# A change to a kernel

A Trainium2 kernel in raw Bass. Each change is traced through the code before it is run; then its result is given, and at the end why.

## The inputs

From the reference program:

~~~python
D_MODEL = 1024
BATCH = 1
SEQ = 1024
DEPTH = 1
DEC_BATCH = 8
DEC_SEQ = 4
PAST_LEN = 2048
PAGE_SIZE = 128
HEAD_DIM = 64
A_HEADS = 8
A_WIDTH = A_HEADS * HEAD_DIM
B_HEADS = 8
B_KV_HEADS = 2
B_GROUP = B_HEADS // B_KV_HEADS
B_WIDTH = B_HEADS * HEAD_DIM
B_KV_WIDTH = B_KV_HEADS * HEAD_DIM
MIX_WIDTH = A_WIDTH + B_WIDTH
DECAY_LORA = 64
ICLR_LORA = 64
GATE_LORA = 128
SHIFT_W = 3 * A_WIDTH + DECAY_LORA + ICLR_LORA + GATE_LORA
IN_W = SHIFT_W + B_WIDTH + 2 * B_KV_WIDTH
WINDOW = 128
ATTN_BLOCK = 128
N_GROUPS = 4
EXPERTS_PER_GROUP = 4
N_EXPERTS = N_GROUPS * EXPERTS_PER_GROUP
TOP_K_INNER = 2
EXPERT_FF = 512
MOE_BLOCK = 128
RMS_EPS = 1e-6
LNX_EPS = 64e-5
DECAY_OFFSET = 0.5
kernel_name = "hymba_rwkv7_swa_sink_hiermoe_step"
~~~

The reference program's inputs, by name, type and shape:

~~~text
x_prompt: float32 [1, 1024, 1024]
x_sample: float32 [8, 4, 1024]
state_rwkv: float32 [1, 8, 8, 64, 64]
state_shift: float32 [1, 8, 1792]
cache_win_k: float32 [1, 8, 128, 2, 64]
cache_win_v: float32 [1, 8, 128, 2, 64]
norm_mix_g: float32 [1, 1024]
w_in: float32 [1, 1024, 2560]
mu_shift: float32 [1, 1792]
w_decay0: float32 [1, 512]
w_decay_up: float32 [1, 64, 512]
w_iclr0: float32 [1, 512]
w_iclr_up: float32 [1, 64, 512]
w_gate_up: float32 [1, 128, 512]
k_k: float32 [1, 512]
k_a: float32 [1, 512]
r_k: float32 [1, 8, 64]
lnx_g: float32 [1, 512]
lnx_b: float32 [1, 512]
attn_sink: float32 [1, 8]
attn_norm_g: float32 [1, 512]
w_out: float32 [1, 1024, 1024]
norm_ffn_g: float32 [1, 1024]
w_route_group: float32 [1, 1024, 4]
b_route_group: float32 [1, 4]
w_route_expert: float32 [1, 1024, 16]
b_route_expert: float32 [1, 16]
w_exp_gate: float32 [1, 16, 1024, 512]
w_exp_up: float32 [1, 16, 1024, 512]
w_exp_down: float32 [1, 16, 512, 1024]
norm_final_g: float32 [1024]
~~~

## The kernel

This version passes the check below. Parts that the changes do not touch are left out, as marked.

~~~python
import numpy as np
import concourse.bass as bass
from concourse import mybir
from contextlib import ExitStack
F32 = mybir.dt.float32
I32 = mybir.dt.int32
U8 = mybir.dt.uint8
ALU = mybir.AluOpType
ACT = mybir.ActivationFunctionType
AX = mybir.AxisListType
P = 128
D = 1024
KB = D // P
SEQ = 1024
# ... lines 15 to 29 left out
HP = AH // 2
# ... lines 31 to 47 left out
LV = 6
CH = 64
NC = SEQ // CH
NB_ = 2
JB = NT // NB_
DECAY = float(np.exp(-0.5))
RMS_EPS, LNX_EPS = 1e-6, 64e-5
LOG_EXP = "natural_log_exp_and_others"
SRC_BLOCK = [14, 15, 16, 17, 4, 5, 6, 7, 0, 1, 2, 3, 8, 9, 10, 11, 18, 19, 12, 13]
Q_, KK_, VV_, LORA, GD = 0, 16, 17, 18, 19
K_, R_, V_ = (lambda hp: 4 + hp), (lambda hp: 8 + hp), (lambda hp: 12 + hp)
ORDER = [KK_, VV_, 0, 1, 2, 3, LORA] + [f(hp) for hp in range(HP) for f in (K_, V_, R_)] + [GD]
THIRDS = [(0, 0), (1, 0), (0, 1), (1, 1), (0, 2), (1, 2)] + [(n, g) for n in range(2, 20) for g in range(3)]
ARENA = 20 * W + KB * W + HP * W1 + 15504
SEMS = """vecs_in shift_in x0 x1 x2 x3 sumsq ms_ok std_ok h_ok hT_ps hT_ok vec_ps vec_ok w0 w1 w2 p_ps p_ok
# ... lines 63 to 69 stand in the diff
ln_ok fs_pe fs_dve fs_act f_mean f_yc f_sq f_var f_std f_gate f_sc f_mx wo_in x2_in g_in g_ps g_x2 g_lt g_lt_ok g_lg
h2o0 h2o1 hot hot_ps i_ok n_rounds
t1_ok smp4_ok lg_ok
xa_ps xa_ok xb_ps xb_ok gu_ps sl_ok ac_ok ya_ps yo_act yo_dve yst0 yst1 wd0 wd1 passed s_ok dve_r xg0 xg1 xq0 xq1
fin xs_in fo_out fn_act fn_dve """
SORT_W = 4 * NE + 2 * NE + 1
def constants():
    i = np.arange(P)
    ident = np.eye(P)
    head_ones = (i[:, None] // HD == i[None, :] // HD) * 1.0
    strict = (i[:, None] < i[None, :]) * 1.0
    r, k = i % CH, np.arange(CH)
    m64 = np.concatenate([r[:, None] < k[None, :], r[:, None] <= k[None, :]], axis=1) * 1.0
    eye64 = np.tile(np.eye(HD), (2, 1))
# ... lines 84 to 87 left out
    table = np.concatenate([ident, head_ones, head_ones / HD, strict, m64, eye64, ones, iota, tokid, tokid <= TOK, TOK + i[:, None] + 1, 4 * (TOK + P + i[:, None] % 32 + 1), i[:, None] // 32 - 4, i[:, None] % 32 == np.arange(32)[None, :]], axis=1)
    levels = []
    for lv in range(LV):
        m = 1 << lv
        low = (k[:, None] // (2 * m) == k[None, :] // (2 * m)) & (k[:, None] % (2 * m) >= m) & (k[None, :] % (2 * m) < m)
        levels += [np.tile(low, (2, 1)), np.tile(low.T, (2, 1))]
# ... lines 94 to 117 left out
TABLE = ["ident", "head_ones", "head_mean", "strict", "m64", "eye64", "ones", "iota", "tokid", "valid", "spareA", "spareB", "quarter", "stack"]
TABLE_W = dict(ident=P, head_ones=P, head_mean=P, strict=P, m64=P, eye64=HD, ones=P, iota=CAP, tokid=NT + 1, valid=NT + 1, spareA=1, spareB=1, quarter=1, stack=32)
VECS = ["norm_mix_g", "mu_shift", "w_decay0", "w_iclr0", "k_k", "k_a", "r_k", "lnx_g", "lnx_b", "attn_norm_g", "norm_ffn_g"]
VEC_ROWS = [8, 14, 4, 4, 4, 4, 4, 4, 4, 4, 8]
def program(nc, i, o):
    ctx = ExitStack()
    with ctx:
# ... lines 125 to 129 left out
        at, T = 0, {}
        for n in TABLE:
            T[n] = table[:, at:at + TABLE_W[n]]
            at += TABLE_W[n]
        ident = T["ident"]
        level = sb("level", [P, 2 * LV * CH], U8)
# ... lines 136 to 166 left out
        levelf = part(KN0 + P, 2 * LV * CH)
# ... lines 168 to 175 left out
        NBT = [part(a + W1, SEQ) for a in kn]
# ... lines 177 to 203 left out
        D_ = {}
        for n, a in (("Vt", C0), ("Bt", C0 + 1024), ("ZG", C0 + 2048), ("TT", C0 + 4096), ("LB", WR0), ("LK", WR0 + 2048), ("M", WR0 + 4096)):
            D_[n] = part(a, 2048 if n in ("ZG", "LB", "LK", "M") else 1024)
        assert C0 + 5120 <= WR0
        Kt = pT[:, LORA, 0:1024].rearrange("p (b j c) -> p b j c", b=NB_, j=JB)
        Vt, Bt = (D_[n].rearrange("p (b j c) -> p b j c", b=NB_, j=JB) for n in ("Vt", "Bt"))
        ZG, M, LB, LK = (D_[n].rearrange("p (b u j c) -> p b u j c", b=NB_, u=2, j=JB) for n in ("ZG", "M", "LB", "LK"))
        TT = D_["TT"].rearrange("p (b h t) -> p b h t", b=NB_, h=2 * JB)
        TLU = D_["M"].rearrange("p (b a h t) -> p b a h t", b=NB_, a=2, h=2 * JB)
        TL, U = TLU[:, :, 0], TLU[:, :, 1]
        so1 = sb("so1", [HD, P])
        Sout = [part(C0 + 5120, P)[0:HD], so1[:, :], D_["TT"][0:HD, 0:P], D_["TT"][0:HD, P:2 * P]]
# ... lines 216 to 314 left out
        for n, k in (("stackP", 32), ("key", 16), ("above", 16), ("t32", 32), ("cp", 16), ("capE", 16), ("ct", 18),
# ... lines 316 to 340 left out
        ps = ctx.enter_context(nc.psum_tensor("ps", [P, 8, 512], F32))
# ... lines 342 to 359 left out
        def row(h):
            return slice(h % 2 * HD, (h % 2 + 1) * HD)
        def chunk(c):
            return slice(c * CH, (c + 1) * CH)
        def nth(hp, b, lv, levels):
            return NB_ * levels * hp + NB_ * (lv - 1) + b + 1
        def z_of(hp):
            return pT[:, K_(hp), 1:1 + SEQ]
# ... lines 368 to 380 left out
        def _(sp):
# ... lines 382 to 432 left out
            for gp in range(GRP // 2):
                sp.dma_start(sinkb[:, 4 * gp:4 * gp + 4].rearrange("p (v n) -> p v n", v=BKV), i["attn_sink"].rearrange("o (v g n) -> o g v n", v=BKV, n=2)[:, gp].to_broadcast([P, BKV, 2])).then_inc(s["bias_in"], 16)
            for kv in range(BKV):
                sp.dma_start(sinks[:, kv:kv + 1], sink[kv * GRP:(kv + 1) * GRP][:, None, None].to_broadcast([GRP, NS, 1])).then_inc(s["bias_in"], 16)
# ... lines 437 to 441 left out
            for n, (dst, src) in enumerate((("cache_win_k_sample", "cache_win_k"), ("cache_win_v_sample", "cache_win_v"))):
                flat = lambda ap: ap[0].rearrange("b t v d -> b t (v d)")
                sp.dma_start(flat(o[dst])[:, 0:WIN - DT, :], flat(i[src])[:, DT:, :]).then_inc(s["win_out"], 16)
                sp.dma_start(flat(o[dst])[:, WIN - DT:, :], kvnew[:, n * P:(n + 1) * P]).then_inc(s["win_out"], 16)
# ... lines 446 to 463 left out
            sp.wait_ge(s["scaled"], 2 * HP)
# ... lines 465 to 490 left out
            sp.wait_ge(s["ryl_ok"], NB_ * HP)
# ... lines 492 to 502 left out
            sp.dma_start(gffn, i["norm_ffn_g"].to_broadcast([P, D])).then_inc(s["g_in"], 16)
# ... lines 504 to 506 left out
            sp.dma_start(rbias[:, 0:NG], i["b_route_group"].to_broadcast([P, NG])).then_inc(s["g_in"], 16)
            sp.dma_start(rbias[:, NG:NG + NE], i["b_route_expert"].to_broadcast([P, NE])).then_inc(s["g_in"], 16)
# ... lines 509 to 519 left out
            sp.dma_start(gfin, i["norm_final_g"][None, :].to_broadcast([P, D])).then_inc(s["shift_in"], 16)
# ... lines 521 to 598 left out
        def piece(p):
            return slice(p * 512, (p + 1) * 512)
# ... lines 601 to 606 left out
        def _(pe):
# ... lines 608 to 642 left out
            def lora(hp):
                c = slice(hp * P, (hp + 1) * P)
# ... lines 645 to 659 left out
            def kk_norm(hp):
                pe.wait_ge(s["kk_sq"], hp + 1)
                pe.wait_ge(s["gates_ok"], 2 * hp + 2)
                for g, (a, m) in enumerate(G3B):
                    last = pe.matmul(ps[:, 2 + g, 0:m], T["head_ones"], tD[:, a:a + m], start=True, stop=True)
                last.then_inc(s["kk_ps"], 1)
            def bonus(hp):
                pe.wait_ge(s["bonus_in"], hp + 1)
                for g, (a, m) in enumerate(G3B):
                    last = pe.matmul(ps[:, 5 + g, 0:m], T["head_ones"], tB[:, a:a + m], start=True, stop=True)
# ... lines 670 to 735 left out
            def s_scores(kv):
                r = slice(kv * HD, (kv + 1) * HD)
# ... lines 738 to 755 left out
            def s_out():
                pe.wait_ge(s["sa_act"], 7)
                for kv in range(BKV):
                    r = slice(kv * HD, (kv + 1) * HD)
# ... lines 760 to 802 left out
            QUAD = ((0, 0), (1, 1), (0, 1), (1, 0))
            SQUARE = ((0, 0), (1, 0), (0, 1), (1, 1))
            SWAP = ((0, 0), (0, 1), (1, 1), (1, 0))
            def r_turn(hp, b):
                m = 2 * hp + b
                if m == 0:
                    pe.wait_ge(s["scaled"], 2)
# ... lines 810 to 814 left out
                for n, src in enumerate((v_of(hp), z_of(hp), KBT[hp], NBT[hp])):
                    for j in range(JB):
                        last = pe.transpose(ps[:, 4 * b + n, j * P:(j + 1) * P], src[:, (JB * b + j) * P:(JB * b + j + 1) * P], ident)
                    last.then_inc(s["rt_ps"], 1)
            def r_left(hp, b):
                m = 2 * hp + b
                for n, L in enumerate((NBT, KBT)):
                    pe.wait_ge(s["rt_act"], 3 * m + 2 * n + 1)
                    pe.wait_ge(s["rt_dve"], m + 1)
                    for j in range(JB):
                        for e, u in QUAD:
                            ct = chunk(2 * (JB * b + j) + e)
# ... lines 827 to 843 stand in the diff
                                         start=True, stop=True)
                last.then_inc(s["rg_ps"], 1)
# ... lines 846 to 852 stand in the diff
                    for e, u in SQUARE:
                        last = pe.matmul(ps[row(e ^ u), 4 * b + u, j * CH:(j + 1) * CH], LB[row(e), b, u, j, 0:CH], TL[row(e), b, JB * u + j, :],
                                         start=True, stop=True)
                last.then_inc(s["ru_ps"], 1)
            def r_x(hp, b, lv):
                pe.wait_ge(s["ru_ok"], nth(hp, b, lv, LV - 1))
                pe.wait_ge(s["tr_own"], nth(hp, b, lv, LV - 1))
                pe.wait_ge(s["tr_ok"], nth(hp, b, lv, LV - 1))
                for j in range(JB):
                    for e, u in SWAP:
                        r, h = row(e ^ u), JB * u + j
                        last = pe.matmul(ps[row(e), 4 * b + u, (JB + j) * CH:(JB + j + 1) * CH], TT[r, b, h, :], U[r, b, h, :], start=True, stop=True)
                last.then_inc(s["rx_ps"], 1)
            def r_xt(hp, b):
                pe.wait_ge(s["ru_ok"], nth(hp, b, LV - 1, LV - 1))
                pe.wait_ge(s["tr_own"], nth(hp, b, LV - 1, LV - 1))
                pe.wait_ge(s["tr_ok"], nth(hp, b, LV - 1, LV - 1))
                for h in range(2 * JB):
                    for e in range(2):
                        last = pe.matmul(ps[row(e), 4 * b + 2, h * CH:(h + 1) * CH], U[row(e), b, h, :], TT[row(e), b, h, :], start=True, stop=True)
                last.then_inc(s["rxt_ps"], 1)
            def r_m(hp, b):
                m = 2 * hp + b
                pe.wait_ge(s["rg_ok"], m + 1)
                pe.wait_ge(s["rxt_ok"], m + 1)
                for j in range(JB):
                    for e, u in SWAP:
                        r = row(e ^ u)
                        last = pe.matmul(ps[row(e), 4 * b + u, j * P:(j + 1) * P], TT[r, b, JB * u + j, :], ZG[r, b, u, j, :], start=True, stop=True)
                last.then_inc(s["rm_ps"], 1)
            def both(b, u, j):
                first = C0 + 1024 + (b * JB + j) * P + u * HD
                second = WR0 + ((b * 2 + u) * JB + j) * P + CH
                return part(first, 2 * (second - first)).rearrange("p (a c) -> p a c", a=2)[:, :, 0:CH]
            def r_ra(hp, b):
                m = 2 * hp + b
                pe.wait_ge(s["rm_ok"], 2 * m + 2)
                if hp:
                    pe.wait_ge(s["ry_ok"], hp)
                else:
                    pe.wait_ge(s["f_mx"], 1)
                for j in range(JB):
                    for e, u in QUAD:
                        out = ps[row(u), 4 * b + 2 + e, :].rearrange("p (a j t) -> p a j t", a=2, j=JB)[:, :, j]
                        last = pe.matmul(out, M[row(e), b, u, j, 0:HD], both(b, u, j)[row(e)], start=True, stop=True)
                last.then_inc(s["rra_ps"], 1)
            def r_s(hp, b):
                pe.wait_ge(s["rm_ok"], 4 * hp + 2 * b + 2)
                for j in range(JB):
                    for e, u in QUAD:
                        pe.matmul(ps[row(u), 4 * b + e, j * CH:(j + 1) * CH], Kt[row(e), b, j, row(u)], Vt[row(e), b, j, row(u)],
                                  start=True, stop=False, skip_group_check=True)
                    for e, u in QUAD:
                        last = pe.matmul(ps[row(u), 4 * b + e, j * CH:(j + 1) * CH], Bt[row(e), b, j, row(u)], M[row(e), b, u, j, HD:],
                                         start=False, stop=True, skip_group_check=True)
                last.then_inc(s["rs_ps"], 1)
# ... lines 909 to 914 stand in the diff
                                  start=True, stop=False, skip_group_check=True)
                    for e, u in QUAD:
                        last = pe.matmul(ps[row(u), 4 * b + 2 + e, j * CH:(j + 1) * CH], M[row(e), b, u, j, HD:], LB[row(e), b, u, j, CH:],
                                         start=False, stop=True, skip_group_check=True)
                last.then_inc(s["ryl_ps"], 1)
            def r_step(hp, c):
                if c == 1:
                    pe.wait_ge(s["rs_ok"], 2 * hp + 2)
                    pe.wait_ge(s["re_ok"], 4 * hp + 4)
                    if hp + 1 < HP:
                        pe.wait_ge(s["rg_ok"], 2 * hp + 4)
# ... lines 926 to 929 left out
                for u in range(2):
                    last = pe.matmul(ps[row(u), 7, 0:HD], z_of(hp)[row(u), chunk(c)], NBT[hp][row(u), chunk(c - 1)], start=True, stop=True)
                last.then_inc(s["rsc_ps"], 1)
            def r_read(hp):
# ... lines 934 to 938 left out
                for c in range(1, NC):
                    for u in range(2):
                        last = pe.matmul(ps[row(u), 3 + c % 2 * 4, c // 2 * CH:(c // 2 + 1) * CH], NBT[hp][row(u), chunk(c - 1)], r_of(hp)[row(u), chunk(c)],
                                         start=True, stop=True)
                last.then_inc(s["ryy_ps"], 1)
            def b_sums(n, g):
                if g == 0:
                    pe.wait_ge(s["f_sq"], n + 1)
                    if n == 0:
                        pe.wait_ge(s["rg_ok"], 1)
                    elif n == 2:
                        pe.wait_ge(s["f_mx"], 1)
                        pe.wait_ge(s["rg_ok"], 3)
                last = pe.matmul(ps[:, 3, :], T["ones"], osq[:, g, :], start=(n % 2 == 0 and g == 0), stop=(n % 2 == 1 and g == 1))
# ... lines 953 to 960 left out
            def sf_turn(h, bank):
                pe.wait_ge(s["rsb_ok"], (NC - 1) * (h + 1))
                if h < HP - 2:
                    pe.wait_ge(s["rg_ok"], 2 * (h + 2) + 1)
                pe.transpose(ps[0:HD, bank, 0:P], NBT[h][:, chunk(NC - 1)], ident).then_inc(s["sf_ps"], 1)
            def g_mean(h, p, bank):
# ... lines 967 to 971 left out
                pe.matmul(ps[:, bank, :], T["head_mean"], YT[h][:, piece(p)], start=True, stop=True).then_inc(s["f_mean"], 1)
            def g_var(h, p, bank):
# ... lines 974 to 976 left out
                pe.matmul(ps[:, bank, :], T["head_mean"], gsq[:, piece(p)], start=True, stop=True).then_inc(s["f_var"], 1)
# ... lines 978 to 989 left out
            def y_mean():
                pe.wait_ge(s["fs_act"], 1)
                pe.matmul(ps[:, 6, 0:P], T["head_mean"], yS.rearrange("p h t -> p (h t)"), start=True, stop=True).then_inc(s["fs_pe"], 1)
            def y_var():
                pe.wait_ge(s["fs_act"], 2)
                pe.matmul(ps[:, 6, 0:P], T["head_mean"], gsqS, start=True, stop=True)
                for g in range(GRP):
                    pe.matmul(ps[:, 6, P:P + NS], T["ones"], osqS[:, g * NS:(g + 1) * NS], start=(g == 0), stop=(g == GRP - 1))
# ... lines 998 to 1008 left out
            def early_fill(hp, lv):
                h = hp - 2
                if hp == 0 and lv in (2, 3):
                    b_sums(lv - 2, 0)
                elif hp == 1 and lv in (1, 2):
                    b_sums(lv + 1, 0)
                elif hp >= 2 and lv == 1:
                    sf_turn(h, 3)
# ... lines 1017 to 1025 left out
                    if lv <= 2:
                        g_mean(h, lv - 1, 3)
                    elif lv == 3:
                        g_var(h, 0, 3)
                    elif lv == 4:
                        g_gate(h, 0, 3)
                    elif lv == 5:
                        g_var(h, 1, 3)
            for hp in range(HP):
# ... lines 1035 to 1050 stand in the diff
                        early_fill(hp, lv)
                        r_u(hp, 1, lv)
                    if lv < LV - 1:
                        r_x(hp, 0, lv)
                    else:
                        r_xt(hp, 0)
                    step(hp, c + 1)
                    late_fill(hp, lv)
                    if lv < LV - 1:
# ... lines 1060 to 1063 left out
                for b in range(NB_):
# ... lines 1065 to 1073 left out
                for b in range(NB_):
                    r_ra(hp, b)
                r_s(hp, 1)
                for b in range(NB_):
# ... lines 1078 to 1168 left out
            def logits(q):
# ... lines 1170 to 1174 left out
                pe.matmul(ps[0:n, 3, t * 20:(t + 1) * 20], lT[:, q % 2, 0:n], T["stack"][:, 0:20], start=True, stop=True, skip_group_check=True).then_inc(s["g_lg"], 1)
# ... lines 1176 to 1228 left out
            pe.matmul(ps[:, 6, 0:1], rt_["OHs"][:, 0:P], T["ones"][:, 0:1], start=True, stop=True).then_inc(s["r_pe"], 1)
            pe.matmul(ps[:, 7, 0:NTT * NE], T["strict"], rt_["OHs"], start=True, stop=False)
            pe.wait_ge(s["r_act"], 3)
            pe.wait_ge(s["shift_in"], 64)
            pe.matmul(ps[:, 7, 0:NTT * NE], tcol.to_broadcast([P, P]), rt_["tot"], start=False, stop=True).then_inc(s["r_pe"], 1)
            pe.matmul(ps[:, 4, 0:NTT * NE], T["ones"], rt_["OHs"], start=True, stop=True).then_inc(s["r_pe"], 1)
# ... lines 1235 to 1293 left out
            def one_round(r, later):
# ... lines 1295 to 1301 left out
                if not later:
                    pick = T["stack"][:, FIRST:FIRST + 2]
# ... lines 1304 to 1317 left out
                if not later:
                    pe.matmul(ps[:, 2, 16:32], eown[0:2 * NE].to_broadcast([2 * NE, P]), st_["stackP"][0:2 * NE, 0:NE], start=True, stop=True)
                    pe.matmul(ps[:, 2, 32:48], st_["cown"][0:2 * NE].to_broadcast([2 * NE, P]), st_["stackP"][0:2 * NE, 0:NE], start=True, stop=True)
                    pe.matmul(ps[:, 2, 48:64], st_["capown"].to_broadcast([P, P]), ident[:, 0:NE], start=True, stop=True).then_inc(s["r_pe"], 1)
# ... lines 1322 to 1349 left out
        def _(act):
# ... lines 1351 to 1356 left out
            def evict(q):
# ... lines 1358 to 1364 left out
                act.copy(pT[:, pos, a:a + m], ps[:, q % 2, 0:m]).then_inc(s["p_ok"], 1)
                if n >= 6 and g == 2:
                    act.wait_ge(s["p_ok"], q + 1)
                    c = SRC_BLOCK[pos]
                    act.copy(pT[:, pos, 1 + SEQ:W:DT + 1], shT[:, c * DB:(c + 1) * DB]).then_inc(s["prev_ok"], 1)
# ... lines 1370 to 1372 left out
            def gates(hp):
                act.wait_ge(s["lora_ps"], hp + 1)
                if hp:
                    act.wait_ge(s["scaled"], 2 * hp)
# ... lines 1377 to 1400 left out
            def smp_copy(hp):
                for n in range(2):
# ... lines 1403 to 1405 left out
                    act.copy(smp[:, 3 * n:3 * n + 3, :], ps[0:NP5, 2 + n, 0:3 * P].rearrange("p (a c) -> p a c", a=3)).then_inc(s["smp_ok"], 1)
                act.wait_ge(s["ptail_ps"], hp + 1)
                for n, f in enumerate((K_, R_, V_)):
                    c = SRC_BLOCK[f(hp)]
                    last = act.copy(shout[:, c * P:(c + 1) * P], ps[0:1 + DB, 4, n * P:(n + 1) * P])
                last.then_inc(s["ptail_ok"], 1)
            def v_turned():
                act.wait_ge(s["sa_pe"], 1)
                act.copy(vtok.rearrange("p c d -> p (c d)").rearrange("p (b c) -> p b c", b=2), ps[:, 2:4, :])
                act.copy(klast, ps[:, 4, 0:P])
                act.copy(kvnew, ps[0:NS, 4, P:3 * P]).then_inc(s["sa_act"], 1)
# ... lines 1417 to 1424 left out
            def a_turned(u):
# ... lines 1426 to 1430 left out
                act.copy(pt[:, kv, :, first:, :], ps[:, 4:6, :].rearrange("p b (h k q) -> p (b h) k q", h=2, k=2)[:, :, first:, :]).then_inc(s["pt_ok"], 1)
            def a_store(t):
                act.wait_ge(s["ob_ps"], t + 1)
                act.copy(pT[:, Q_:Q_ + GRP, 1 + t * P:1 + (t + 1) * P], ps[:, 6, :].rearrange("p (g q) -> p g q", g=GRP)).then_inc(s["ob_ok"], 1)
            def s_cached(n):
                act.wait_ge(s["sa_pe"], 2 + n)
                act.copy(kcT[:, 4 * n:4 * n + 4, :].rearrange("p b k -> p (b k)"), ps[:, 7, :]).then_inc(s["sa_act"], 1)
            def s_scored(kv):
                act.wait_ge(s["sa_pe"], 4 + kv)
                act.copy(sst0[:, kv * P:(kv + 1) * P], ps[:, 7, 0:P])
                act.copy(sst1[:, kv * P:(kv + 1) * P], ps[0:NS, 7, P:2 * P]).then_inc(s["sa_act"], 1)
# ... lines 1442 to 1446 left out
            def s_turned():
                act.wait_ge(s["sa_pe"], 7)
                act.copy(spk0, ps[:, 7, 0:2 * P])
                act.copy(spk1, ps[0:NS, 7, 2 * P:4 * P]).then_inc(s["sa_act"], 1)
            def s_store():
                act.wait_ge(s["sa_pe"], 8)
                act.copy(qs[:, :], ps[:, 7, 0:P]).then_inc(s["sa_act"], 1)
# ... lines 1454 to 1474 left out
            act.copy(vecs[:, :], ps[:, 7, 0:sum(VEC_ROWS)]).then_inc(s["vec_ok"], 1)
            for t in range(1, 5):
                norm(t)
            for h in range(120):
# ... lines 1479 to 1483 left out
                elif h == 15:
                    act.wait_ge(s["vec_ps"], 2)
                    act.copy(shT[:, :], ps[:, 7, P:P + 14 * DB]).then_inc(s["vec_ok"], 1)
# ... lines 1487 to 1515 left out
            def sf_copy(h, bank):
                act.wait_ge(s["sf_ps"], h + 1)
                act.copy(Sout[h], ps[0:HD, bank, 0:P]).then_inc(s["sf_ok"], 1)
# ... lines 1519 to 1528 left out
            def y_copy():
                act.wait_ge(s["fs_pe"], 1)
                act.copy(yS.rearrange("p h t -> p (h t)"), ps[:, 6, 0:P]).then_inc(s["fs_act"], 1)
                act.activation(osqS, qs[:, :], ACT.Square)
            def y_square():
                act.wait_ge(s["fs_dve"], 1)
                act.activation(gsqS, yS.rearrange("p h t -> p (h t)"), ACT.Square).then_inc(s["fs_act"], 1)
            def y_log():
                act.wait_ge(s["fs_pe"], 3)
                act.activation(grsS[:, 0:P], ps[:, 6, 0:P], ACT.Ln, bias=eps[:, 1:2])
                act.activation(grsS[:, P:P + NS], ps[:, 6, P:P + NS], ACT.Ln, scale=1.0 / (BH * HD), bias=eps[:, 0:1]).then_inc(s["fs_act"], 1)
# ... lines 1540 to 1547 stand in the diff
            def u_out(hp, b, lv):
                act.wait_ge(s["ru_ps"], nth(hp, b, lv, LV - 1))
                act.copy(U[:, b].rearrange("p (u j) t -> p u (j t)", u=2), ps[:, 4 * b:4 * b + 2, 0:JB * CH]).then_inc(s["ru_ok"], 1)
            def gained(hp, b):
                act.wait_ge(s["rg_ps"], 2 * hp + b + 1)
                act.copy(ZG[:, b, :, :, HD:], ps[:, 4 * b + 2:4 * b + 4, 0:JB * CH].rearrange("p u (j c) -> p u j c", j=JB)).then_inc(s["rg_ok"], 1)
            def first_fill(hp, lv):
                h = hp - 2
                if hp >= 2:
                    if lv == 2:
                        g_square(h, 0)
                    elif lv == 3:
                        g_square(h, 1)
            def second_fill(hp, lv):
# ... lines 1562 to 1567 left out
                elif hp == 1:
# ... lines 1569 to 1572 left out
                    elif lv == 5:
                        act.wait_ge(s["ptail_ps"], HP + 1)
                        act.copy(shout2, ps[0:1 + DB, 3, 0:2 * P]).then_inc(s["ptail_ok"], 1)
# ... lines 1576 to 1578 left out
            for hp in range(HP):
                for b in range(NB_):
                    m = 2 * hp + b
                    if hp:
                        act.wait_ge(s["ryl_ps"], m - 1)
                    for n, dst in ((0, Vt), (2, Kt), (3, Bt)):
                        act.wait_ge(s["rt_ps"], 4 * m + n + 1)
                        act.copy(dst[:, b].rearrange("p j c -> p (j c)"), ps[:, 4 * b + n, :]).then_inc(s["rt_act"], 1)
                for b in range(NB_):
                    m = 2 * hp + b
# ... lines 1589 to 1608 stand in the diff
                    act.wait_ge(s["rm_ps"], m + 1)
                    for u in range(2):
                        act.copy(M[:, b, u].rearrange("p j c -> p (j c)"), ps[:, 4 * b + u, :]).then_inc(s["rm_ok"], 1)
                if hp == 1:
                    act.wait_ge(s["mixed"], 14)
                    act.activation(sgd, sgd, ACT.Sigmoid).then_inc(s["lora_act"], 1)
                    act.preload_act_table_set(LOG_EXP)
                for b in range(NB_):
                    m = 2 * hp + b
                    act.wait_ge(s["ryl_ps"], m + 1)
                    act.copy(by_chunk(YT[hp], b), ps[:, 4 * b + 2:4 * b + 4, 0:JB * CH].rearrange("p e (j t) -> p e j t", j=JB)).then_inc(s["ryl_ok"], 1)
# ... lines 1620 to 1637 left out
            def square_half(q, j):
# ... lines 1639 to 1641 left out
                if q == 0 and j == 0:
                    act.wait_ge(s["ryl_ok"], NB_ * HP)
# ... lines 1644 to 1655 left out
            def first_turned(q):
                n = toks(OUT[q])
                act.wait_ge(s["hT_ps"], 2 * NTT + 2 * q + 1)
                if q >= 2:
                    act.wait_ge(s["g_lt"], q - 1)
                act.copy(h2T[:, q % 2, 0:4, 0:n], ps[:, 2, 0:4 * n].rearrange("p (k c) -> p k c", k=4)).then_inc(s["hT_ok"], 1)
            def routed(q):
# ... lines 1663 to 1666 left out
                act.copy(lT[:, q % 2, 0:n], ps[:, 7, 0:n]).then_inc(s["g_lt_ok"], 1)
            def sample_out(q):
                act.wait_ge(s["g_ps"], 2 * q + 1)
                for j in range(4):
                    last = act.copy(smp4[j], ps[j * NS:(j + 1) * NS, 4 * (q % 2), 0:256])
# ... lines 1672 to 1675 left out
            first_turned(0)
# ... lines 1677 to 1680 left out
            first_turned(1)
# ... lines 1682 to 1684 left out
            first_turned(2)
# ... lines 1686 to 1689 left out
            first_turned(3)
            routed(3)
            first_turned(4)
# ... lines 1693 to 1695 left out
            for q in (6, 7):
                square_half(q, 0)
                first_turned(q - 1)
# ... lines 1699 to 1702 left out
            first_turned(7)
            routed(7)
            first_turned(8)
# ... lines 1706 to 1713 left out
            act.copy(tcol, ps[:, 6, 0:1]).then_inc(s["r_act"], 1)
            act.wait_ge(s["hot_ps"], 1)
            act.copy(slotsF, ps[:, 5, 0:CAP]).then_inc(s["r_act"], 1)
            def turned(g, a):
                for j in range(2):
                    act.wait_ge(s["xa_ps"], 2 * g + (j + 1))
                    act.copy(xgT[:, a, 4 * j:4 * j + 4, 0:P], ps[:, j, :].rearrange("p (k c) -> p k c", k=4)).then_inc(s["xa_ok"], 1)
# ... lines 1721 to 1798 left out
        def _(dve):
# ... lines 1800 to 1823 left out
            def x_turned(t):
# ... lines 1825 to 1827 left out
                for j in range(2):
# ... lines 1829 to 1832 left out
                    if t < NT:
                        dve.tensor_tensor(dst, src, g[:, :, None].to_broadcast([P, 4, n]), ALU.mult).then_inc(s["hT_ok"], 1)
# ... lines 1835 to 1846 left out
            def prepare(hp):
# ... lines 1848 to 1854 left out
                if hp:
                    dve.wait_ge(s["scaled"], 2 * hp - 1)
                for c in range(NT):
                    last = dve.tensor_tensor_scan(tE[:, c * P:(c + 1) * P], T["ones"], tA[:, c * P:(c + 1) * P], 0.0, ALU.mult, ALU.add)
                link(last)
                c3 = tE[:, 0:SEQ].rearrange("p (c t) -> p c t", t=CH)
                link(dve.tensor_copy(gam[:, 0, hp, :], c3[:, :, CH // 2 - 1]))
                link(dve.tensor_tensor(c3, c3, gam[:, 0, hp, :][:, :, None].to_broadcast([P, NC, CH]), ALU.subtract))
                dve.tensor_copy(gam[:, 1, hp, :], c3[:, :, CH - 1])
# ... lines 1864 to 1881 left out
                def scaled_rows():
                    dve.wait_ge(s["exps"], 4 * hp + 4)
                    dve.tensor_tensor(NBT[hp], tC[:, 0:SEQ], PINV[hp], ALU.mult)
# ... lines 1885 to 1927 left out
            def a_norm(u):
# ... lines 1929 to 1934 left out
                dve.tensor_tensor(pn[:, :, a:], sc[:, b, :, a:], ast[:, 56 + 4 * b:60 + 4 * b][:, :, None].to_broadcast([P, GRP, 2 * P - a]), ALU.mult).then_inc(s["p_norm"], 1)
# ... lines 1936 to 1942 left out
            def s_norm():
# ... lines 1944 to 1946 left out
                dve.tensor_tensor(ssc, ssc, ast[:, 44:46][:, :, None].to_broadcast([P, 2, 160]), ALU.mult).then_inc(s["sa_dve"], 1)
# ... lines 1948 to 1962 left out
                prepare(hp)
            def lm(lv, tr, n):
                k = 2 * lv + tr
                return level[:, k * CH:(k + 1) * CH][:, None, :].to_broadcast([P, n, CH])
            m64 = T["m64"][:, None, :].to_broadcast([P, JB, P])
            def r_turned(hp, b):
                m = 2 * hp + b
                dve.wait_ge(s["rt_ps"], 4 * m + 2)
                zt = ps[:, 4 * b + 1, :].rearrange("p (j u c) -> p j u c", j=JB, u=2)
# ... lines 1972 to 2002 stand in the diff
            def r_xt_in(hp, b):
                dve.wait_ge(s["rxt_ps"], 2 * hp + b + 1)
                dve.copy_predicated(TT[:, b], lm(LV - 1, 1, 2 * JB), ps[:, 4 * b + 2, :].rearrange("p (h t) -> p h t", t=CH)).then_inc(s["rxt_ok"], 1)
            def r_stepped(hp, c):
                dve.wait_ge(s["rsc_ps"], (NC - 1) * hp + c)
                st = NBT[hp][:, chunk(c)]
                dve.scalar_tensor_tensor(st, ps[:, 7, 0:HD], gamma[:, hp, c:c + 1], st, ALU.mult, ALU.add).then_inc(s["rsb_ok"], 1)
            def r_reads(hp):
                dve.wait_ge(s["ryl_ok"], 2 * hp + 2)
# ... lines 2012 to 2017 left out
            def r_outer(hp, b):
# ... lines 2019 to 2023 left out
                dve.tensor_tensor(by_chunk(z_of(hp), b), src[:, 0], T["eye64"][:, None, None, :].to_broadcast([P, 2, JB, HD]), ALU.add).then_inc(s["re_ok"], 1)
            def r_states(hp, b):
# ... lines 2026 to 2028 left out
                dve.tensor_tensor(by_chunk(NBT[hp], b), ps[:, 4 * b:4 * b + 2, 0:JB * CH].rearrange("p e (j t) -> p e j t", j=JB),
                                  g[:, :, :, None].to_broadcast([P, 2, JB, HD]), ALU.mult).then_inc(s["rs_ok"], 1)
# ... lines 2031 to 2084 left out
                    elif lv == 4:
                        g_final(h, 0, 3)
            dve.wait_ge(s["level_ok"], 2)
            dve.wait_ge(s["gamma_ok"], 1)
            for hp in range(HP):
                r_turned(hp, 0)
                if hp == 0:
                    dve.wait_ge(s["prev_ok"], 14)
                    dve.tensor_copy(tails[:, SRC_BLOCK[GD], :], pT[:, GD, SEQ:W:DT + 1]).then_inc(s["tails_ok"], 1)
# ... lines 2094 to 2109 stand in the diff
                        r_x_in(hp, 0, lv)
                    else:
                        r_xt_in(hp, 0)
                    stepped(hp, c + 1)
                    if lv < LV - 1:
                        r_transpose(hp, 0, lv)
                        r_x_in(hp, 1, lv)
                    else:
                        r_xt_in(hp, 1)
                    stepped(hp, c + 2)
# ... lines 2120 to 2125 stand in the diff
                for f in (r_outer, r_states):
                    for b in range(NB_):
                        f(hp, b)
            for c in range(1, NC):
                r_stepped(HP - 1, c)
                if c in (4, 5):
                    g_center(2, c - 4, 7 - c)
                elif c == 6:
                    y_center()
# ... lines 2135 to 2241 left out
            wide = lambda ap, k: ap[:, :, None].to_broadcast([P, NTT, k])
            lg = lgs
            first4 = T["iota"][:, 0:4][:, None, :].to_broadcast([P, NTT, 4])
# ... lines 2245 to 2258 left out
            link(dve.tensor_tensor(pr, le, by("ohg", 4)[:, :, :, None].to_broadcast([P, NTT, NG, EPG]), ALU.mult))
# ... lines 2260 to 2262 left out
            link(dve.tensor_tensor(by("ohg", 4), by("ohg", 4), wide(T["valid"], 4), ALU.mult))
# ... lines 2264 to 2269 left out
            for name, oh in (("OH1", oh1), ("OH2", oh2)):
                O = X[name].rearrange("p (t g j) -> p t g j", t=NTT, g=NG)
                link(dve.tensor_tensor(O, by("ohg", 4)[:, :, :, None].to_broadcast([P, NTT, NG, EPG]),
                                       oh[:, :, None, :].to_broadcast([P, NTT, NG, EPG]), ALU.mult))
# ... lines 2274 to 2279 left out
            for k, name in enumerate(("OH1", "OH2")):
                ks = slice(k * NTT, (k + 1) * NTT)
                dve.tensor_tensor(OHX[:, ks, 0], by(name, NE), wide(T["tokid"], NE), ALU.mult)
# ... lines 2283 to 2285 left out
            for k, name in enumerate(("OH1", "OH2")):
                ks = slice(k * NTT, (k + 1) * NTT)
# ... lines 2288 to 2310 left out
            def one_round(r, later):
# ... lines 2312 to 2316 left out
                for a, b in HOTS:
                    n = b - a
                    dve.tensor_tensor(hot[:, a:b, :], T["iota"][:, None, :].to_broadcast([P, n, CAP]), X["rk"][:, a:b][:, :, None].to_broadcast([P, n, CAP]),
                                      ALU.is_equal).then_inc(s["hot"], 1)
                if not later:
# ... lines 2322 to 2329 left out
                    link(dve.tensor_tensor(by4x4(st_["above"]), by4x4(st_["key"]), st_["least"][:, :, None].to_broadcast([P, NG, EPG]), ALU.is_equal))
# ... lines 2331 to 2338 left out
                    link(dve.tensor_scalar(st_["qf"], ps[:, 6, 40:41], float(TQ), T["quarter"], ALU.mult, ALU.add))
# ... lines 2340 to 2346 left out
                dve.scalar_tensor_tensor(slots, T["iota"], st_["capown"], ps[:, 5, 0:CAP], ALU.is_lt, ALU.mult).then_inc(s["hot"], 1)
# ... lines 2348 to 2350 left out
                again(dve.tensor_scalar(X["u16"], ps[:, 6, 0:NE], float(TQ), T["quarter"], ALU.mult, ALU.add))
# ... lines 2352 to 2354 left out
                again(dve.tensor_scalar(X["t16"], ps[:, 7, 0:NE], 0.0, T["spareA"], ALU.is_equal, ALU.mult))
# ... lines 2356 to 2361 left out
                again(dve.tensor_scalar(X["cnt"], ps[:, 6, 0:NE], 0.0, T["spareB"], ALU.is_equal, ALU.mult))
# ... lines 2363 to 2369 left out
                if not later:
# ... lines 2371 to 2375 left out
                    for k, name in enumerate(("OH1", "OH2")):
                        ks = slice(k * NTT, (k + 1) * NTT)
                        link(dve.tensor_tensor(by("prod", NE), by(name, NE), st_["capE"][:, None, :].to_broadcast([P, NTT, NE]), ALU.mult))
                        link(dve.tensor_reduce(st_["ct"][:, ks], by("prod", NE), AX.X, ALU.add))
                def rounds_needed():
                    more = X["rank"][:, 0:(ROUNDS - 1) * NE].rearrange("p (j e) -> p j e", e=NE)
                    over = st_["over"][:, 0:ROUNDS - 1]
                    link(dve.tensor_tensor(more, T["iota"][:, 1:ROUNDS][:, :, None].to_broadcast([P, ROUNDS - 1, NE]),
                                           caps[:, 0:NE][:, None, :].to_broadcast([P, ROUNDS - 1, NE]), ALU.mult))
                    link(dve.tensor_tensor(more, st_["cp"][:, None, :].to_broadcast([P, ROUNDS - 1, NE]), more, ALU.is_gt))
# ... lines 2386 to 2391 left out
                again(dve.tensor_tensor(X["rk"], X["rk"], st_["ct"], ALU.subtract))
# ... lines 2393 to 2457 left out
        def _(pool):
# ... lines 2459 to 2462 left out
            for hp in range(HP):
                pool.wait_ge(s["bonus_in"], hp + 1)
                pool.wait_ge(s["exps"], 4 * hp + 3)
                pool.tensor_tensor(r_of(hp), r_of(hp), tE[:, 0:SEQ], ALU.mult).then_inc(s["scaled"], 1)
                pool.wait_ge(s["kbt_ok"], hp + 1)
                pool.tensor_tensor(z_of(hp), tD[:, 0:SEQ], tA[:, 0:SEQ], ALU.mult).then_inc(s["scaled"], 1)
# ... lines 2469 to 2482 left out
            for t in range(DT):
                row = lambda a: svv[:, t, a, :][:, None, :].to_broadcast([P, HD // 2, HD])
                link(pool.tensor_tensor(stm, sst, row(0), ALU.mult))
                pool.tensor_tensor(sst, sst, row(3), ALU.mult)
                sum_keys(ssa[:, :, None])
                link(pool.tensor_tensor(stm, row(1), ssa[:, :, None].to_broadcast([P, HD // 2, HD]), ALU.mult))
                link(pool.tensor_tensor(sst, sst, stm, ALU.add))
                v = svv[:, t, 5, 0:HD // 2]
                link(pool.tensor_tensor(stm, row(2), v[:, :, None].to_broadcast([P, HD // 2, HD]), ALU.mult))
                link(pool.tensor_tensor(sst, sst, stm, ALU.add))
                link(pool.tensor_tensor(stm, sst, row(4), ALU.mult))
                sum_keys(sy[:, t, :, None])
            pool.nop().then_inc(s["sr_ok"], 1)
            pool.wait_ge(s["ryl_ok"], NB_ * HP)
# ... lines 2497 to 2500 left out
            pool.tensor_tensor(wr32[:, :, 0:NG + NE], wr32[:, :, 0:NG + NE], V["norm_ffn_g"][:, :, None].to_broadcast([P, KB, NG + NE]), ALU.mult).then_inc(s["g_in"], 1)
# ... lines 2502 to 2605 left out
~~~

## The check

Each version is built for the chip and then run in the instruction-level simulator with its race detector on. The run must end, and the outputs must be finite and agree with the reference within bounds. A version can fail by a data race, a semaphore race, a deadlock, NaN or inf, wrong values, a read of memory that it has not written, or a refusal by the build. The simulator fills memory that was never written with NaN and refuses most reads of bytes that still belong to an earlier tile. The race detector takes semaphore waits and drains, with what follows from them, as order. Queue order serves between TensorE's matmuls and transposes, except in the row-tile case below; on another engine it does not order a compute instruction's write after an earlier compute instruction's read, whatever the distance. It also counts as data races, when nothing orders them, two engines on one PSUM bank and 32-partition quadrant, reads included; two matmuls from different row tiles of one tiling mode into one bank and quadrant; and two Pool instructions in which different Q7 cores both read or both write the same 16 partitions, the cores being counted from each operand's start partition. A wait on an engine's compute instruction covers its earlier compute instructions. Most reads of SBUF or PSUM bytes last written under another tensor's name are refused, padding included.

## Change 1, to the kernel above

~~~diff
--- before.py
+++ after.py
@@ -63,7 +63,7 @@
 prev_ok dve mixed lora_act lora_ps gates_ok kk_sq kk_ps kk_ms kk_std bonus_in bonus_ps exps scaled
 kbt_ok blk_done tails_ok ptail_ps ptail_ok win_out ptail_out smp_ps smp_ok cum_ok
 kvs_ok bias_in level_ok sc_ps sc_ok m_ok e_ok p_norm pt_ps pt_ok ob_ps ob_ok gamma_ok
-rt_ps rt_act rt_dve r_eye rl_ps rl_ok rc_ps rc_ok rg_ps rg_ok ru_ps ru_ok rx_ps rx_ok rxt_ps rxt_ok rm_ps rm_ok
+rt_ps rt_act rt_dve r_eye rl_ps rl_act rl_ok lm_ok rg_ps rg_ok ru_ps ru_ok rx_ps rx_ok rxt_ps rxt_ok rm_ps rm_ok
 rra_ps re_ok rs_ps rs_ok ryl_ps ryl_ok rsc_ps rsb_ok ryy_ps ry_ok sf_ps sf_ok
 sa_pe sa_act sa_dve tr_swap tr_own tr_ok r_dve r_act r_pe
 sv_out sv_in pool sr_ok sy_out st_out
@@ -827,17 +827,10 @@
                             last = pe.matmul(ps[row(e), 4 * b + 2 * n + u, j * P:(j + 1) * P], L[hp][row(u), ct], zr_of(hp)[row(u), :, ct],
                                              start=True, stop=True)
                     last.then_inc(s["rl_ps"], 1)
-            def r_cross(hp, b):
-                m = 2 * hp + b
-                pe.wait_ge(s["rl_ok"], 4 * m + 2)
-                for j in range(JB):
-                    for e, u in QUAD:
-                        ct = chunk(2 * (JB * b + j) + e)
-                        last = pe.matmul(ps[row(e), 4 * b + u, j * CH:(j + 1) * CH], z_of(hp)[row(u), ct], NBT[hp][row(u), ct], start=True, stop=True)
-                last.then_inc(s["rc_ps"], 1)
             def r_gain(hp, b):
                 m = 2 * hp + b
-                pe.wait_ge(s["rl_ok"], 4 * m + 4)
+                pe.wait_ge(s["rl_ok"], 2 * m + 2)
+                pe.wait_ge(s["rl_act"], 2 * m + 2)
                 for j in range(JB):
                     for e, u in SQUARE:
                         last = pe.matmul(ps[row(e ^ u), 4 * b + 2 + u, j * CH:(j + 1) * CH], LK[row(e), b, u, j, 0:CH], Vt[row(e), b, j, row(u)],
@@ -846,7 +839,8 @@
             def r_u(hp, b, lv):
                 m = 2 * hp + b
                 if lv == 1:
-                    pe.wait_ge(s["rc_ok"], m + 1)
+                    pe.wait_ge(s["rl_act"], 2 * m + 1)
+                    pe.wait_ge(s["tr_own"], nth(hp, b, 1, LV - 1))
                 else:
                     pe.wait_ge(s["rx_ok"], nth(hp, b, lv - 1, LV - 2))
                 for j in range(JB):
@@ -909,6 +903,7 @@
             def r_local(hp, b):
                 m = 2 * hp + b
                 pe.wait_ge(s["re_ok"], 2 * m + 2)
+                pe.wait_ge(s["lm_ok"], m + 1)
                 for j in range(JB):
                     for e, u in QUAD:
                         pe.matmul(ps[row(u), 4 * b + 2 + e, j * CH:(j + 1) * CH], Vt[row(e), b, j, row(u)], LK[row(e), b, u, j, CH:],
@@ -1035,16 +1030,14 @@
                 for f in (r_turn, r_left):
                     for b in range(NB_):
                         f(hp, b)
-                r_cross(hp, 0)
-                r_gain(hp, 0)
                 for lv in range(1, LV):
                     c = 3 * (lv - 1) + 1
                     r_u(hp, 0, lv)
                     if lv == 1:
-                        r_cross(hp, 1)
+                        r_gain(hp, 0)
+                        r_u(hp, 1, lv)
+                        early_fill(hp, lv)
                         r_gain(hp, 1)
-                        early_fill(hp, lv)
-                        r_u(hp, 1, lv)
                         step(hp, c)
                     else:
                         step(hp, c)
@@ -1540,8 +1533,21 @@
             def y_exp():
                 act.wait_ge(s["fs_act"], 3)
                 act.activation(grsS, grsS, ACT.Exp, scale=-0.5).then_inc(s["fs_act"], 1)
+            def left_raw(hp, b, n):
+                act.wait_ge(s["rl_ps"], 2 * (2 * hp + b) + n + 1)
+                src = ps[:, 4 * b + 2 * n:4 * b + 2 * n + 2, :]
+                if n == 0:
+                    act.copy(LB[:, b].rearrange("p u j c -> p u (j c)"), src).then_inc(s["rl_act"], 1)
+                else:
+                    act.copy(LK[:, b, :, :, CH:], src.rearrange("p u (j c) -> p u j c", j=JB)[:, :, :, CH:]).then_inc(s["rl_act"], 1)
+            def first_turned(hp, b):
+                act.wait_ge(s["rl_ok"], 2 * (2 * hp + b) + 1)
+                flat = lambda ap: ap.rearrange("p j t -> p (j t)")
+                for e in range(2):
+                    act.copy(flat(TT[row(e), b, JB:2 * JB, :]), flat(U[row(1 - e), b, JB:2 * JB, :]))
+                act.copy(flat(TT[:, b, 0:JB, :]), flat(U[:, b, 0:JB, :])).then_inc(s["tr_ok"], 1)
             def swap_rows(hp, b, lv):
-                act.wait_ge(s["tr_swap"], nth(hp, b, lv + 1, LV - 1))
+                act.wait_ge(s["tr_swap"], nth(hp, b, lv, LV - 2))
                 for e in range(2):
                     last = act.copy(TT[row(e), b, JB:2 * JB, :].rearrange("p j t -> p (j t)"), ps[row(1 - e), 4 * b + 2, 0:JB * CH])
                 last.then_inc(s["tr_ok"], 1)
@@ -1589,20 +1595,29 @@
                     if m == 0:
                         act.wait_ge(s["scaled"], 2 * HP)
                         act.wait_ge(s["mixed"], 14)
-                    act.copy(TL[:, b], T["eye64"][:, None, :].to_broadcast([P, 2 * JB, CH])).then_inc(s["r_eye"], 1)
+                    act.copy(U[:, b], T["eye64"][:, None, :].to_broadcast([P, 2 * JB, CH])).then_inc(s["r_eye"], 1)
                 if hp == 1:
                     b_square(2)
-                gained(hp, 0)
+                left_raw(hp, 0, 0)
+                first_turned(hp, 0)
+                left_raw(hp, 0, 1)
+                left_raw(hp, 1, 0)
                 for lv in range(1, LV):
-                    swap_rows(hp, 0, lv - 1)
+                    if lv > 1:
+                        swap_rows(hp, 0, lv - 1)
                     u_out(hp, 0, lv)
+                    if lv == 1:
+                        first_turned(hp, 1)
+                        left_raw(hp, 1, 1)
+                        gained(hp, 0)
                     first_fill(hp, lv)
+                    if lv > 1:
+                        swap_rows(hp, 1, lv - 1)
+                    u_out(hp, 1, lv)
                     if lv == 1:
                         gained(hp, 1)
                         if hp >= 2:
                             sf_copy(hp - 2, 3)
-                    swap_rows(hp, 1, lv - 1)
-                    u_out(hp, 1, lv)
                     second_fill(hp, lv)
                 for b in range(NB_):
                     m = 2 * hp + b
@@ -1972,31 +1987,39 @@
                 dve.tensor_copy(ZG[:, b, 0, :, 0:HD], zt[:, :, 0])
                 dve.tensor_copy(ZG[row(1), b, 1, :, 0:HD], zt[row(0), :, 1])
                 dve.tensor_copy(ZG[row(0), b, 1, :, 0:HD], zt[row(1), :, 1]).then_inc(s["rt_dve"], 1)
-            def r_masked(hp, b, n):
+            def r_paired(hp, b):
                 m = 2 * hp + b
-                if m == 0 and n == 0:
-                    dve.wait_ge(s["scaled"], 2 * HP)
-                dve.wait_ge(s["rl_ps"], 2 * m + n + 1)
+                dve.wait_ge(s["r_eye"], m + 1)
+                dve.wait_ge(s["rl_ps"], 2 * m + 1)
+                src = ps[:, 4 * b:4 * b + 2, :].rearrange("p u (j c) -> p u j c", j=JB)[:, :, :, 0:CH]
+                dve.copy_predicated(U[:, b].rearrange("p (u j) t -> p u j t", u=2), lm(0, 1, 2 * JB).rearrange("p (u j) t -> p u j t", u=2), src).then_inc(s["rl_ok"], 1)
+            def r_first(hp, b):
+                dve.wait_ge(s["rl_ok"], 2 * (2 * hp + b) + 1)
                 for u in range(2):
-                    src = ps[:, 4 * b + 2 * n + u, :].rearrange("p (j c) -> p j c", j=JB)
-                    dve.tensor_tensor((LB, LK)[n][:, b, u], src, m64, ALU.mult).then_inc(s["rl_ok"], 1)
-            def r_crossed(hp, b):
-                dve.wait_ge(s["r_eye"], 2 * hp + b + 1)
-                dve.wait_ge(s["rc_ps"], 2 * hp + b + 1)
-                for u in range(2):
-                    last = dve.copy_predicated(TL[:, b, JB * u:JB * (u + 1), :], lm(0, 0, JB), ps[:, 4 * b + u, 0:JB * CH].rearrange("p (j c) -> p j c", j=JB))
-                last.then_inc(s["rc_ok"], 1)
+                    hs = slice(JB * u, JB * (u + 1))
+                    last = dve.transpose(TL[:, b, hs, :].rearrange("p j t -> p (j t)"), U[:, b, hs, :].rearrange("p j t -> p (j t)"))
+                last.then_inc(s["tr_own"], 1)
+            def r_strict(hp, b):
+                m = 2 * hp + b
+                dve.wait_ge(s["rl_ps"], 2 * m + 2)
+                src = ps[:, 4 * b + 2:4 * b + 4, :].rearrange("p u (j c) -> p u j c", j=JB)[:, :, :, 0:CH]
+                dve.tensor_tensor(LK[:, b, :, :, 0:CH], src, T["m64"][:, None, None, 0:CH].to_broadcast([P, 2, JB, CH]), ALU.mult).then_inc(s["rl_ok"], 1)
+            def r_reaching(hp, b):
+                m = 2 * hp + b
+                dve.wait_ge(s["rl_act"], 2 * m + 2)
+                for L in (LB, LK):
+                    x = L[:, b, :, :, CH:]
+                    last = dve.tensor_tensor(x, x, T["m64"][:, None, None, CH:].to_broadcast([P, 2, JB, CH]), ALU.mult)
+                last.then_inc(s["lm_ok"], 1)
             def r_x_in(hp, b, lv):
                 dve.wait_ge(s["rx_ps"], nth(hp, b, lv, LV - 2))
                 dve.copy_predicated(TL[:, b].rearrange("p (u j) t -> p u j t", u=2), lm(lv, 0, 2 * JB).rearrange("p (u j) t -> p u j t", u=2),
                                     ps[:, 4 * b:4 * b + 2, JB * CH:].rearrange("p u (j t) -> p u j t", t=CH)).then_inc(s["rx_ok"], 1)
             def r_transpose(hp, b, lv):
-                if lv == 0:
-                    dve.wait_ge(s["rc_ok"], 2 * hp + b + 1)
+                dve.wait_ge(s["rx_ok"], nth(hp, b, lv, LV - 2))
+                dve.wait_ge(s["tr_ok"], nth(hp, b, lv, LV - 1))
+                if lv == 1:
                     dve.wait_ge(s["rg_ok"], 2 * hp + b + 1)
-                else:
-                    dve.wait_ge(s["rx_ok"], nth(hp, b, lv, LV - 2))
-                    dve.wait_ge(s["tr_ok"], nth(hp, b, lv, LV - 1))
                 flat = lambda ap, u: ap[:, b, JB * u:JB * (u + 1), :].rearrange("p j t -> p (j t)")
                 dve.transpose(ps[:, 4 * b + 2, 0:JB * CH], flat(TL, 1)).then_inc(s["tr_swap"], 1)
                 dve.transpose(flat(TT, 0), flat(TL, 0)).then_inc(s["tr_own"], 1)
@@ -2094,16 +2117,16 @@
                     mix_part(GD, tB, GD_CUT - 1, W1, W1, GD_CUT - 2).then_inc(s["mixed"], 1)
                     dve.tensor_copy(bv0s, BV[0][:, SEQ:W1])
                 r_turned(hp, 1)
-                r_masked(hp, 0, 0)
-                r_masked(hp, 0, 1)
-                r_crossed(hp, 0)
-                r_masked(hp, 1, 0)
-                r_transpose(hp, 0, 0)
-                r_masked(hp, 1, 1)
-                r_crossed(hp, 1)
+                r_paired(hp, 0)
+                r_first(hp, 0)
+                r_strict(hp, 0)
+                r_paired(hp, 1)
+                r_first(hp, 1)
+                r_strict(hp, 1)
                 for lv in range(1, LV):
                     c = 3 * (lv - 1) + 1
-                    r_transpose(hp, 1, lv - 1)
+                    if lv > 1:
+                        r_transpose(hp, 1, lv - 1)
                     stepped(hp, c)
                     early_norm(hp, lv)
                     if lv < LV - 1:
@@ -2120,6 +2143,9 @@
                     late_norm(hp, lv)
                 if hp >= 2:
                     g_scale(hp - 2, 1, 3)
+                for b in range(NB_):
+                    r_reaching(hp, b)
+                if hp >= 2:
                     g_final(hp - 2, 1, 3)
                 if hp:
                     r_reads(hp - 1)
~~~

### Trace

1. Hunks in order.
- SEMS: `r_eye rl_ps rl_act rl_ok lm_ok` replaces `rc_ps rc_ok`.
- PE: `r_cross` goes. `r_gain` waits `rl_ok` 2m+2 and `rl_act` 2m+2. `r_u` at lv 1 waits `rl_act` 2m+1 and `tr_own`. `r_local` gains an `lm_ok` wait. Level 1 becomes r_u 0, r_gain 0, r_u 1, early_fill, r_gain 1.
- ACT: new `left_raw` (PSUM banks 4b+2n, 4b+2n+1 into LB or the right half of LK) and `first_turned` (U into TT). `swap_rows` is counted with LV-2. The eye goes to U instead of TL, and the loop is reordered.
- DVE: `r_paired` (banks 4b, 4b+1 into U), `r_first` (U to TL by transpose), `r_strict` (banks 4b+2, 4b+3 into the left half of LK), `r_reaching` (in-place masks on the right halves of LB and LK). `r_transpose` starts at lv 1. `r_reaching` is called before `g_final(hp - 2, 1, 3)`.

2. Names. `rc_ps` and `rc_ok` leave with `r_cross` and `r_crossed`, and no printed wait still uses them. `first_turned(hp, b)` shares a name with the later `def first_turned(q)` in the same ACT function. The hp loop runs as Python before the second `def` is executed, so it calls the two-argument form, and `first_turned(0)` comes after the rebinding. This holds.

3. Counts, hp=0.
- `rl_act`: left_raw(0,0,0)=1, (0,0,1)=2, (0,1,0)=3, (0,1,1)=4. The waits 2m+1 and 2m+2 fit for m=0 and m=1.
- `rl_ok`: paired 0=1, strict 0=2, paired 1=3, strict 1=4, matching 2m+1 and 2m+2.
- `tr_own`: r_first gives 1 and 2; r_transpose at lv 1..4 for two b gives 8 more, 10 per hp, which is NB_*(LV-1). nth(0,1,1,5)=2 fits, and hp=3 starts at 31.
- `tr_swap`: 8 per hp, and `nth(hp, b, lv, LV - 2)` gives 1 for lv=1, b=0, and 8 for lv=4, b=1.
- `tr_ok`: 2 from first_turned plus 8 from swap_rows, 10 per hp.
All agree.

4. Deadlock? PE: r_u(0,0,1) needs `rl_act` 1 and `tr_own` 1. ACT gives left_raw(0,0,0) after `rl_ps` 1. DVE gives r_paired after `r_eye` 1 and r_first next. ACT then does first_turned(0,0) on `rl_ok` 1, left_raw(0,0,1) and left_raw(0,1,0), whose `rl_ps` 2 and 3 come from r_left, earlier on PE. u_out(0,0,1) follows r_u. first_turned(0,1) needs `rl_ok` 3 from r_paired(0,1), which waits only on `r_eye` 2 and `rl_ps` 3. gained(0,0) needs r_gain, which waits `rl_ok` 2 and `rl_act` 2. r_transpose(0,0,1) needs `rg_ok` 1, and DVE reaches it after r_x_in. No printed cycle appears.

5. Who reads the r_left banks? PE writes `ps[row(e), 4 * b + 2 * n + u, ...]` over both halves of the partitions and increments `rl_ps` after each n. For hp=0, b=0, n=0 these are banks 0 and 1, all four quadrants, `rl_ps` = 1. Two engines now read them:
- ACT: `act.wait_ge(s["rl_ps"], 1)`, then `act.copy(LB[...], ps[:, 0:2, :])`, then `rl_act`.
- DVE: `dve.wait_ge(s["r_eye"], 1)`, `dve.wait_ge(s["rl_ps"], 1)`, then `copy_predicated(U, mask, ps[:, 0:2, ...])`, then `rl_ok`.
Is one ordered after the other? The DVE wait on `r_eye` 1 covers ACT's U copy for b=0 only. In ACT order come the eye for b=0, the eye for b=1, then left_raw(0,0,0), so the LB copy lies after the increment that DVE waits for. ACT's first wait on `rl_ok` is in first_turned(0,0), after left_raw. DVE has no wait on `rl_act` before r_reaching. At hp=0 `b_square(2)` is skipped. The ACT lines between the eye and left_raw, and the DVE lines of r_paired, are all printed in the diff.
Both reads become ready on the same `rl_ps` and nothing orders them. The Trainium skill's PSUM page states that ScalarE and VectorE reads on one bank and quadrant collide, reads against reads included, and that colliding readers get wrong data. The check counts this as a data race.

6. The same for n=1: left_raw(0,0,1) reads banks 2 and 3 after `rl_ps` 2 and, through first_turned, `rl_ok` 1. r_strict(0,0) reads banks 2 and 3 after `rl_ps` 2 and increments `rl_ok` to 2. ACT waits only for 1, and DVE waits for no `rl_act`. A second unordered pair. For b=1, left_raw(0,1,0) against r_paired(0,1) on banks 4 and 5 is a third.

7. Was the earlier form exposed? The removed `r_masked` read these banks on DVE alone, and `r_crossed` read banks that r_cross rewrote after `rl_ok`. The two-engine read comes from this change.

8. Value check of unmasked LB. r_u multiplies raw `LB[..., 0:CH]` with TL, and r_x_in keeps only entries of the level's lower block by predicate. TL and TT are block-diagonal at that level, so the kept block depends only on the matching block of L. The missing strict mask does not change kept entries. U's eye plus paired entries replaces the former TL seed, transposed into it. `r_paired` predicates only 2x2 pairs inside 32x32 blocks, so the blockwise transpose in r_first suffices there.

9. The late mask. `r_reaching` rewrites LB's right half, and `both` starts its second operand at WR0 + ... + CH, which is LB's right half. `r_ra` waits `rm_ok` and, for hp=0, `f_mx` 1; for hp≥1 `ry_ok` hp. Only `r_local` waits `lm_ok`. At hp≥1, r_reads(hp-1) follows r_reaching on DVE, so an increment there would cover it. Where `f_mx` is incremented is left out, so the hp=0 case stays open and is at most a further unordered write and read.

10. r_gain writes banks 2 and 3 after `rl_ok` 2m+2 and `rl_act` 2m+2, so both readers are done. r_u writes banks 0 and 1 after `rl_act` 2m+1 and `tr_own`, which lies behind r_paired on DVE. The PE side of these banks is covered; only ACT against DVE is not.

11. Weighing. Counts and wait chains fit, and no deadlock or build refusal shows. The first fault met is ACT's `left_raw(0,0,0)` with DVE's `r_paired(0,0)` on PSUM banks 0 and 1, unordered on any schedule, repeated for n=1 and b=1. The open question of r_ra against r_reaching ranks below. Forecast: the race detector should report a PSUM bank conflict at the first hp.

Verdict before the run: it fails with a data race (chance of passing: 4 in 100).

### Result

The version failed with a data race.

~~~text
PsumBankConflict: PSUM bank conflict (core 0): DVE READ(ps) and the earlier Activation READ(ps) both use PSUM bank 0, partitions 0-31, and nothing orders them: the earlier instruction is Activation instruction #280 and engine DVE is only synchronized with Activation instructions through #278.
Prior Instruction I-10385 : ACT TensorCopy wait:S[rl_ps]>=1 out=[dt.float32@arena_set+29820:[[49580, 128], [1, 1024]]] in=[dt.float32@ps_set:[[4096, 128], [1, 1024]]]  update:S[rl_act]++1
Current Instruction I-12656 : DVE CopyPredicated wait:S[rl_ps]>=1 out=[dt.float32@arena_set+34428:[[49580, 128], [1, 512]]] in=[dt.uint8@level_set+64:[[768, 128], [0, 2], [0, 4], [1, 64]], dt.float32@ps_set:[[4096, 128], [128, 8], [1, 64]]]  update:S[rl_ok]++1
~~~

## Trying a fix

Steps 5 and 6 found this: I-10385 is `left_raw`, I-12656 is `r_paired`, both past `rl_ps` 1 on bank 0. DVE must wait for `rl_act`, in `r_strict` too. Order is likewise missing for step 9's `r_ra`, and for `u_out` overwriting `U` behind `first_turned`'s read.

~~~diff
--- before.py
+++ after.py
@@ -881,4 +881,5 @@
             def r_ra(hp, b):
                 m = 2 * hp + b
+                pe.wait_ge(s["lm_ok"], m + 1)
                 pe.wait_ge(s["rm_ok"], 2 * m + 2)
                 if hp:
@@ -1553,4 +1554,6 @@
                 last.then_inc(s["tr_ok"], 1)
             def u_out(hp, b, lv):
+                if lv == 1:
+                    act.wait_ge(s["tr_ok"], nth(hp, b, 1, LV - 1))
                 act.wait_ge(s["ru_ps"], nth(hp, b, lv, LV - 1))
                 act.copy(U[:, b].rearrange("p (u j) t -> p u (j t)", u=2), ps[:, 4 * b:4 * b + 2, 0:JB * CH]).then_inc(s["ru_ok"], 1)
@@ -1992,4 +1995,5 @@
                 dve.wait_ge(s["r_eye"], m + 1)
                 dve.wait_ge(s["rl_ps"], 2 * m + 1)
+                dve.wait_ge(s["rl_act"], 2 * m + 1)
                 src = ps[:, 4 * b:4 * b + 2, :].rearrange("p u (j c) -> p u j c", j=JB)[:, :, :, 0:CH]
                 dve.copy_predicated(U[:, b].rearrange("p (u j) t -> p u j t", u=2), lm(0, 1, 2 * JB).rearrange("p (u j) t -> p u j t", u=2), src).then_inc(s["rl_ok"], 1)
@@ -2003,4 +2007,5 @@
                 m = 2 * hp + b
                 dve.wait_ge(s["rl_ps"], 2 * m + 2)
+                dve.wait_ge(s["rl_act"], 2 * m + 2)
                 src = ps[:, 4 * b + 2:4 * b + 4, :].rearrange("p u (j c) -> p u j c", j=JB)[:, :, :, 0:CH]
                 dve.tensor_tensor(LK[:, b, :, :, 0:CH], src, T["m64"][:, None, None, 0:CH].to_broadcast([P, 2, JB, CH]), ALU.mult).then_inc(s["rl_ok"], 1)
~~~

Each raw copy now finishes before DVE reads its banks, and the counts 2m+1 and 2m+2 follow ACT's order. `r_strict(hp, 1)` waits through `u_out(hp, 0, 1)` and `first_turned(hp, 1)`, which need from DVE nothing later than `r_first(hp, 0)` and `r_paired(hp, 1)`, both ahead of it on DVE, so no cycle forms. `r_ra` gets masked `LB`, and `u_out` follows the copy that reads `U`. What remains is an overlap of arena regions in left-out lines, or a value fault from the unmasked product; a pass is more likely. Chance of passing: 80 in 100.

The patched version passed the check.

The run confirms the four added orders together; none was tested alone, and the patched version was not run on a chip. The patch cures the fault: ACT's reads of the `r_left` banks now end before DVE's begin. It gives up the overlap of those reads, and `r_strict(hp, 1)` now waits until ACT is past `u_out(hp, 0, 1)`. At hp ≥ 1 the new wait in `r_ra` is likely covered already by `ry_ok`. At hp=0 the try's statement that order is missing at `r_ra` rests on the left-out lines that increment `f_mx`; the printed code does not show it.

## Why change 1 failed

The rule comes from the check: two engines on one PSUM bank and 32-partition quadrant, reads included, need an order. Before the change `r_masked` read the `r_left` banks on DVE alone.

The check also does not let queue order on ACT place a write after an earlier read. Before the change the level-1 input of TT came from `r_transpose` and `swap_rows`, so ACT did not read U ahead of `u_out`. No run showed this second fault by itself.

A chip could return wrong data too, if the two bank reads overlap in time: the Trainium skill's PSUM page gives ScalarE-read with VectorE-read on one bank and quadrant as a measured collision with mostly wrong data.

The trace in hindsight. Step 5 decided it, and its order of ACT instructions agrees with the message. Step 3 holds: 10 `tr_own`, 8 `tr_swap` and 10 `tr_ok` per hp.

The n=1 and b=1 pairs of step 6 follow from the code; the run stopped before showing them. Step 9 rested on left-out lines (`f_mx`, `r_reads`), and no run settles it: the patched version makes `r_ra` wait `lm_ok`, but that wait was not tested alone.

One fault was missed: `u_out` at level 1 overwrites U, which `first_turned` reads on ACT, with no wait on `tr_ok`. The patched version adds that wait; not run separately.

To carry over. When a change lets ScalarE and VectorE both read the same 32-partition quadrant of one PSUM bank, look for a wait that orders the two readers against each other; a shared wait on the matmul's semaphore releases both at once.
